# A change to a kernel

A Trainium2 kernel in Tile. Each change is traced through the code before it is run; then its result is given, and at the end why.

## The inputs

From the reference program:

~~~python
D_MODEL = 1024
BATCH = 1
SEQ = 1024
DEPTH = 1
DEC_BATCH = 8
DEC_SEQ = 4
PAST_LEN = 8192
PAGE_SIZE = 128
D_MIX = D_MODEL
A_HEADS = 4
A_HEAD_DIM = D_MIX // 16
A_WIDTH = A_HEADS * A_HEAD_DIM
A_CHUNK = 128
B_HEADS = 8
B_KEY_DIM = D_MIX // 16
B_VAL_DIM = D_MIX // 16
B_KEY_WIDTH = B_HEADS * B_KEY_DIM
B_WIDTH = B_HEADS * B_VAL_DIM
B_CHUNK = 16
C_WIDTH = D_MIX // 4
C_CONV = 31
D_FF = 4 * D_MODEL
N_IN = 2 * A_WIDTH + 2 * B_KEY_WIDTH + 2 * B_WIDTH + 2 * C_WIDTH
EPS = 1e-6
kernel_name = "hybrid_gmlp_hgrn2_conformer_adaln_step"
_first_inputs = setup_inputs
_narrow_inputs = setup_inputs
~~~

The reference program's inputs, by name, type and shape:

~~~text
x_prompt: float32 [1, 1024, 1024]
x_sample: float32 [8, 4, 1024]
state_hgrn: float32 [1, 8, 8, 64, 64]
state_conv: float32 [1, 8, 30, 256]
c_prompt: float32 [1, 1024]
c_sample: float32 [8, 1024]
w_ada: float32 [1, 1024, 6144]
b_ada: float32 [1, 6144]
g_pre_mix: float32 [1, 1024]
g_post_mix: float32 [1, 1024]
g_pre_mlp: float32 [1, 1024]
g_post_mlp: float32 [1, 1024]
w_in: float32 [1, 1024, 3072]
a_ln_g: float32 [1, 256]
a_ln_b: float32 [1, 256]
a_w_s: float32 [1, 4, 128, 128]
a_b_s: float32 [1, 4, 128]
b_lb: float32 [1, 512]
b_gn_g: float32 [1, 512]
c_w_dw: float32 [1, 31, 256]
c_b_dw: float32 [1, 256]
c_ln_g: float32 [1, 256]
c_ln_b: float32 [1, 256]
w_out: float32 [1, 1024, 1024]
w_up: float32 [1, 1024, 4096]
w_down: float32 [1, 4096, 1024]
~~~

## The kernel

This version passes the check below. Parts that the changes do not touch are left out, as marked.

~~~python
from contextlib import ExitStack
import concourse.bass as bass
import concourse.tile as tile
from concourse import mybir
from concourse._compat import with_exitstack
F32 = mybir.dt.float32
F32R = mybir.dt.float32r
I32 = mybir.dt.int32
AF = mybir.ActivationFunctionType
ALU = mybir.AluOpType
NCH = 3
CW = 352
NT = NCH * CW
NP = 1024
NS = 32
EPS = 1e-6
N_E = 16
T_GROUP = 3.57
V_BADA, V_GPM, V_GOM, V_GPL, V_GOL, V_GN, V_WDW, V_BDW, V_LNG, V_LNB, V_LB = (
    0, 48, 56, 64, 72, 80, 84, 146, 148, 150, 152)
V_N = 156
K_ID, K_ONE, K_BLK, K_MEAN, K_EPS, K_N = 0, 128, 256, 384, 512, 513
M_C64, M_TRIL, M_S4, M_SEQ, M_N = 0, 64, 192, 224, 232
class Metered:
    def __init__(self, eng, price, credit, key):
        self._eng, self._price, self._credit, self._key = eng, price, credit, key
    def __getattr__(self, op):
        f = getattr(self._eng, op)
        def call(**kw):
            out = kw["out"]
            n = 1
            for x in out.shape[1:]:
                n *= x
            self._credit[self._key] -= self._price(op, n, kw)
            return f(**kw)
        return call
def dve_price(op, n, kw):
    if op == "reciprocal":
        return 0.1 + n * 6.25e-3
    if op in ("tensor_scalar", "tensor_copy"):
        return 0.07 + n * 0.55e-3
    return 0.07 + n * 1.04e-3
def act_price(op, n, kw):
    return 0.1 + n * 0.83e-3
def pe_price(op, n, kw):
    if op == "transpose":
        return 0.11
    x = kw["lhsT"]
    if x.dtype == F32R:
        return 0.0
    p, m = x.shape[0], x.shape[1]
    if p == 128 and m > 64:
        return max(0.21, n * 1.68e-3)
    return max(0.03, n * 0.5e-3 if m <= 32 else n * 0.9e-3)
@with_exitstack
def trunk_kernel(ctx: ExitStack, tc: tile.TileContext, xT, cT, wada0, wada, vec, cst, msk, win, wout, wup,
# ... lines 57 to 59 left out
    credit = {"dve": 0.0, "act": 0.0, "pe": 0.0}
    PE = Metered(nc.tensor, pe_price, credit, "pe")
    ACT = Metered(nc.scalar, act_price, credit, "act")
    DVE = Metered(nc.vector, dve_price, credit, "dve")
    POOL, SP = nc.gpsimd, nc.sync
    cp = ctx.enter_context(tc.tile_pool(name="cp", bufs=1))
    wp = ctx.enter_context(tc.tile_pool(name="wp", bufs=2))
    hp = ctx.enter_context(tc.tile_pool(name="hp", bufs=6))
    ep = ctx.enter_context(tc.tile_pool(name="ep", bufs=N_E))
    sp = ctx.enter_context(tc.tile_pool(name="sp", bufs=3))
    pm = ctx.enter_context(tc.tile_pool(name="pm", bufs=3, space=bass.MemoryType.PSUM))
    pb = ctx.enter_context(tc.tile_pool(name="pb", bufs=5, space=bass.MemoryType.PSUM))
    dp = ctx.enter_context(tc.tile_pool(name="dp", bufs=1, space=bass.MemoryType.DRAM))
    mixer = ExitStack()
    mp = mixer.enter_context(tc.tile_pool(name="mp", bufs=1))
    def r(ap):
        return ap.bitcast(F32R)
    def full(name):
        return ep.tile([128, NT], F32, tag="e", name=name)
    held = [0]
    def drop(n=1):
        held[0] -= n
    def room(n=1):
        return held[0] + n <= N_E
    def e(name):
        while not room():
            step(T_GROUP)
        held[0] += 1
        return full(name)
    def e3(name):
        return ep.tile([128, 3, CW], F32, tag="e", name=name)
    def rs(name):
        return sp.tile([128, 512], F32, tag="rs", name=name)
    def bank(name):
        return pb.tile([128, 512], F32, tag="b", name=name)
    queues = {"first": [], "recur": [], "stage": [], "ada": [], "conv": []}
    due = dict.fromkeys(queues, 0.0)
    clock = [0.0]
    def add_task(kind, gen):
        queues[kind].append(gen)
    def step(t):
        clock[0] += t
        for k in ("dve", "act"):
            credit[k] = min(credit[k] + t, t)
        credit["pe"] = min(0.45 * t, 1.7)
        again = True
        while again:
            again = False
            for kind, q in queues.items():
                if q and due[kind] <= clock[0] and min(credit.values()) > 0:
                    try:
                        due[kind] = clock[0] + (next(q[0]) or 0.0)
                    except StopIteration:
                        q.pop(0)
                    again = True
                    break
    def finish():
        while any(queues.values()):
            step(T_GROUP)
    cst_t = cp.tile([128, K_N], F32, name="cst_t")
    SP.dma_start(out=cst_t, in_=cst)
    csT = mp.tile([128, 8, 32], F32, name="csT")
    SP.dma_start(out=csT, in_=cT)
    vec_t = cp.tile([128, V_N], F32, name="vec_t")
    SP.dma_start(out=vec_t, in_=vec)
    msk_t = cp.tile([128, M_N], I32, name="msk_t")
    ident = cst_t[:, K_ID:K_ID + 128]
    ones = cst_t[:, K_ONE:K_ONE + 128]
    blk = cst_t[:, K_BLK:K_BLK + 128]
    mean256 = cst_t[:, K_MEAN:K_MEAN + 128]
    eps = cst_t[:, K_EPS:K_EPS + 1]
    def vc(o, n):
        return vec_t[:, o:o + n]
    jobs = []
    ready = []
# ... lines 135 to 156 left out
    raws = []
    def fetch():
        if jobs:
            src, shape = jobs.pop(0)
            raw = wp.tile(shape, F32, tag="raw", name="raw", bufs=3)
            SP.dma_start(out=raw, in_=src)
            raws.append((raw, shape))
    def split_next():
        if not raws:
            fetch()
        if not raws:
            return
        raw, shape = raws.pop(0)
        n_w[0] += 1
        pool = wpools[n_w[0] % len(wpools)]
        hi = pool.tile(shape, F32, tag="whi", name="whi")
        lo = pool.tile(shape, F32, tag="wlo", name="wlo")
        ACT.copy(out=r(hi), in_=raw)
        DVE.tensor_tensor(out=r(lo), in0=raw, in1=hi, op=ALU.subtract)
        ready.append((hi, lo))
        while jobs and len(raws) < 2:
            fetch()
    def weights():
        while not ready:
            split_next()
        w = ready.pop(0)
        while len(ready) < len(wpools) // 3 + 1 and (raws or jobs):
            split_next()
        return w
    def product(ps, w, xs, nk, first=True, last=True):
        hi, lo = w
        for k in range(nk):
            xh, xl = xs(k)
            a, b = first and k == 0, last and k == nk - 1
            PE.matmul(out=ps, lhsT=r(hi(k)), rhs=r(xh), start=a, stop=False)
            PE.matmul(out=ps, lhsT=r(hi(k)), rhs=r(xl), start=False, stop=False)
            PE.matmul(out=ps, lhsT=r(lo(k)), rhs=r(xh), start=False, stop=b)
    def pm_tile():
        return pm.tile([128, CW], F32, tag="m", name="pmt")
    mod = cp.tile([128, 48, 9], F32, name="mod")
    scT = mp.tile([128, 8, 32], F32, name="scT")
    def add_bada(pt, m, n):
        sp_ = 8 if n == 2 else 4
        DVE.tensor_tensor(
            out=mod[:, m:m + sp_ * n, :].rearrange("p (v i) n -> p v i n", v=n)[:, :, 0:4, :], in0=pt,
            in1=vc(V_BADA + m, sp_ * n).rearrange("p (v i o) -> p v i o", v=n, o=1)[:, :, 0:4, :].to_broadcast(
                [128, n, 4, 9]), op=ALU.add)
    def ada_load(j):
        ts = []
        for kk in range(4):
            raw = ep.tile([128, 2, 512], F32, tag="e", name="rawada")
            SP.dma_start(out=raw, in_=wada0[j, kk])
            ts.append(raw)
        return ts
    def ada_product(raws, sb):
        ps = pb.tile([128, 128], F32, tag="b", name="adaps")
        for kk in range(4):
            for k2 in range(2):
                for g in range(4):
                    PE.matmul(out=ps[32 * g:32 * g + 32, :], lhsT=scT[:, 2 * kk + k2, :],
                              rhs=raws[kk][:, k2, g * 128:g * 128 + 128], start=(kk + k2 == 0),
                              stop=(kk == 3 and k2 == 1), skip_group_check=True)
        ACT.copy(out=sb, in_=ps)
    def ada_turn(sb, half):
        pt = pb.tile([128, 2, 128], F32, tag="b", name="adapt")
        for jj in range(2):
            PE.transpose(out=pt[:, jj, :], in_=sb[:, jj, :], identity=ident)
        add_bada(pt.rearrange("p v (i n) -> p v i n", n=32)[:, :, :, 0:9], 4 * half, 2)
        DVE.scalar_tensor_tensor(out=G1[:, 4 * half:4 * half + 4, :], in0=mod[:, 8 + 4 * half:12 + 4 * half, :],
                                 scalar=1.0, in1=bc9(V_GPM)[:, 4 * half:4 * half + 4, :], op0=ALU.add, op1=ALU.mult)
    def ada(q):
        ps = bank("adaps")
        for k in range(8):
            while not room(4):
                yield 2.0
            raws = [e("rawada") for h2 in range(2)]
            for h2 in range(2):
                SP.dma_start(out=raws[h2][:, 0:1024], in_=wada[q - 1, k, h2])
            yield 7.0
            for j in range(4):
                PE.matmul(out=ps[32 * j:32 * j + 32, :], lhsT=scT[:, k, :],
                          rhs=raws[j // 2][:, (j % 2) * 512:(j % 2) * 512 + 512],
                          start=(k == 0), stop=(k == 7), skip_group_check=True)
            drop(2)
            yield
        while not room(3):
            yield 2.0
        sb = e("adasb")
        ACT.copy(out=sb[:, 0:512], in_=ps)
        yield 3.0
        pt = pb.tile([128, 4, 128], F32, tag="b", name="adapt")
        for i in range(4):
            PE.transpose(out=pt[:, i, :], in_=sb[:, i * 128:(i + 1) * 128], identity=ident)
        add_bada(pt.rearrange("p i (j n) -> p j i n", n=32)[:, :, :, 0:9], 16 * q, 4)
        drop()
        yield
    def bc9(o):
        return vc(o, 8).rearrange("p (k o) -> p k o", o=1).to_broadcast([128, 8, 9])
    def scale_vec(v, o, name):
        t = cp.tile([128, 8, 9], F32, name=name)
        DVE.scalar_tensor_tensor(out=t, in0=mod[:, 8 * v:8 * v + 8, :], scalar=1.0, in1=bc9(o),
                                 op0=ALU.add, op1=ALU.mult)
        return t
    def gate_vec(v, o, name):
        t = cp.tile([128, 8, 9], F32, name=name)
        DVE.tensor_tensor(out=t, in0=mod[:, 8 * v:8 * v + 8, :], in1=bc9(o), op=ALU.mult)
        return t
    KK = ((0, 3), (3, 3), (6, 2))
    def rstd_tile(name):
        return sp.tile([128, CW], F32, tag="rstd", name=name, bufs=2)
    def rstd_from(ps):
        t = rstd_tile("rstd")
        ACT.activation(out=t, in_=ps, func=AF.Sqrt, scale=1.0 / 1024, bias=eps)
        DVE.reciprocal(out=t, in_=t)
        return t
    def sum_squares(src, box):
        sq = hc("sq")
        for kk, (k0, n) in enumerate(KK):
# ... lines 275 to 280 left out
        ps = pb.tile([128, CW], F32, tag="b", name="stps")
        PE.matmul(out=ps, lhsT=ones, rhs=sq[:, 0, :], start=True, stop=True)
        box.append(rstd_from(ps))
        yield
    def seqs(ap):
        n = ap.shape[1]
        return ap[:, :, 1:9].rearrange("p k (b o) -> p k b o", o=1).to_broadcast([128, n, 8, 4])
    def b4(ap):
        return ap.rearrange("p k (b t) -> p k b t", t=4)
    def normed(c, src, rstd, G):
        w = CW if c < 2 else CW - NS
        for kk, (k0, n) in enumerate(KK):
            t = src(kk)
            for i in range(n):
                DVE.scalar_tensor_tensor(out=t[:, i, 0:w], in0=t[:, i, 0:w], scalar=G[:, k0 + i, 0:1],
                                         in1=rstd[:, 0:w], op0=ALU.mult, op1=ALU.mult)
            if c == 2:
                DVE.tensor_tensor(out=t[:, 0:n, w:], in0=t[:, 0:n, w:], in1=rep(rstd[:, w:], n), op=ALU.mult)
                DVE.tensor_tensor(out=b4(t[:, 0:n, w:]), in0=b4(t[:, 0:n, w:]), in1=seqs(G[:, k0:k0 + n, :]),
                                  op=ALU.mult)
            yield kk
    def modulated(c, src, rstd, G, sh, hi, lo):
        w = CW if c < 2 else CW - NS
        for kk in normed(c, src, rstd, G):
# ... lines 305 to 321 left out
            yield
    def rep(ap, n):
        return ap.rearrange("p (o t) -> p o t", o=1).to_broadcast([ap.shape[0], n, ap.shape[1]])
    def hc(name):
        return hp.tile([128, 8, CW], F32, tag="c", name=name)
    def load3(src, name):
        ts = []
        for kk, (k0, n) in enumerate(KK):
            t = e3(f"{name}{kk}")
            SP.dma_start(out=t[:, 0:n, :], in_=src[:, k0:k0 + n, :])
            ts.append(t)
        return lambda kk: ts[kk][:, 0:KK[kk][1], :]
    ACT.activation(out=scT, in_=csT, func=AF.Sigmoid)
    DVE.tensor_tensor(out=scT, in0=scT, in1=csT, op=ALU.mult)
    xs_in = [load3(xT[c], f"x{c}_") for c in range(NCH)]
    for c in range(NCH):
        ps = pb.tile([128, CW], F32, tag="b", name="stps")
        sq = hc("sq")
        for kk, (k0, n) in enumerate(KK):
            ACT.activation(out=sq[:, k0:k0 + n, :], in_=xs_in[c](kk), func=AF.Square)
        for k in range(8):
            PE.matmul(out=ps, lhsT=ones, rhs=sq[:, k, :], start=(k == 0), stop=(k == 7))
        rstd = rstd_from(ps)
        for kk, (k0, n) in enumerate(KK):
            DVE.tensor_tensor(out=xs_in[c](kk), in0=xs_in[c](kk), in1=rep(rstd, n), op=ALU.mult)
    G1 = cp.tile([128, 8, 9], F32, name="G1")
    ada_sb = ep.tile([128, 2, 2, 128], F32, tag="e", name="ada_sb")
    for jj in range(2):
        ada_product(ada_load(2 * jj), ada_sb[:, 0, jj, :])
    w_first = [weights()]
    w_first.append(ready.pop(0))
    ada_raw = ada_load(1)
    SP.dma_start(out=msk_t, in_=msk)
    h = [(hc(f"h{c}hi"), hc(f"h{c}lo")) for c in range(NCH)]
    sh1 = mod[:, 0:8, :]
    def first_h(k, c):
        w = CW if c < 2 else CW - NS
        u = xs_in[c](k // 3)[:, k % 3, :]
        hi, lo = h[c][0][:, k, :], h[c][1][:, k, :]
        if k % 2:
            ACT.activation(out=u[:, 0:w], in_=u[:, 0:w], func=AF.Identity, scale=G1[:, k, 0:1], bias=sh1[:, k, 0:1])
        else:
            DVE.tensor_scalar(out=u[:, 0:w], in0=u[:, 0:w], scalar1=G1[:, k, 0:1], scalar2=sh1[:, k, 0:1],
                              op0=ALU.mult, op1=ALU.add)
        if c == 2:
            us = u[:, w:].rearrange("p (b t) -> p b t", t=4)
            for v, op in ((G1, ALU.mult), (sh1, ALU.add)):
                DVE.tensor_tensor(out=us, in0=us, in1=v[:, k, 1:9].rearrange("p (b o) -> p b o", o=1).to_broadcast(
                    [128, 8, 4]), op=op)
        ACT.copy(out=r(hi), in_=u)
        DVE.tensor_tensor(out=r(lo), in0=u, in1=hi, op=ALU.subtract)
    def first_blocks(evacs):
        pss = [[pm_tile() for c in range(NCH)], [pb.tile([128, CW], F32, tag="b", name="pmt2") for c in range(NCH)]]
        raw = ada_raw
        for k in range(8):
            if k % 4 == 0:
                ada_turn(ada_sb[:, k // 4], k // 4)
            if k in (2, 3):
                ada_product(raw, ada_sb[:, 1, k - 2, :])
                raw = ada_load(3) if k == 2 else None
            for c in range(NCH):
                first_h(k, c)
                for m in range(2):
                    hi, lo = w_first[m]
                    product(pss[m][c], (lambda i: hi[:, k, :], lambda i: lo[:, k, :]),
                            lambda i: (h[c][0][:, k, :], h[c][1][:, k, :]), 1, k == 0, k == 7)
        for m in range(2):
            for c in range(NCH):
                evacs[m](c, pss[m][c])
                step(T_GROUP / 3)
    wT = mp.tile([128, 4, 128], F32, name="wT")
    wTs = mp.tile([32, 4, 32], F32, name="wTs")
    aw_t = ep.tile([128, 4, 128], F32, tag="e", name="aw_t")
    aws_t = mp.tile([32, 4, 32], F32, name="aws_t")
    SP.dma_start(out=aw_t, in_=aw)
    SP.dma_start(out=aws_t, in_=aws)
    POOL.memset(wT, 0.0)
    POOL.memset(wTs, 0.0)
    DVE.copy_predicated(out=wT, mask=rep(msk_t[:, M_TRIL:M_TRIL + 128], 4), data=aw_t)
    DVE.copy_predicated(out=wTs, mask=rep(msk_t[0:32, M_TRIL:M_TRIL + 32], 4), data=aws_t)
    lbw = cp.tile([128, 4, 4], F32, name="lbw")
    lb, omlb, lse, lsr = (lbw[:, i, :] for i in range(4))
    DVE.tensor_tensor(out=lse, in0=vc(V_LB, 4), in1=vc(V_LB, 4), op=ALU.subtract)
    ACT.activation(out=lse, in_=lse, func=AF.Exp)
    DVE.reciprocal(out=lsr, in_=lse)
    DVE.tensor_tensor(out=lse, in0=lse, in1=lsr, op=ALU.mult)
    DVE.tensor_tensor(out=lb, in0=lse, in1=lse, op=ALU.subtract)
    DVE.tensor_scalar(out=omlb, in0=lb, scalar1=-1.0, scalar2=1.0, op0=ALU.mult, op1=ALU.add)
    def in_block(evac):
        hi, lo = weights()
        for c in range(NCH):
            ps = pm_tile()
            product(ps, (lambda k: hi[:, k, :], lambda k: lo[:, k, :]),
                    lambda k: (h[c][0][:, k, :], h[c][1][:, k, :]), 8)
            evac(c, ps)
            step(T_GROUP)
    def ch(t, c):
        return t[:, c * CW:(c + 1) * CW]
    ys = [None] * 8
    cvx = []
    cvq = []
    cva = [None, None]
    cvhist = mp.tile([128, 2, 8, 34], F32, name="cvhist")
    SP.dma_start(out=cvhist[:, :, :, 0:30], in_=sconv)
# ... lines 426 to 431 left out
        SP.dma_start(out=cvp[:, j, :], in_=x[:, 1024:1054])
# ... lines 433 to 452 left out
    def conv_blocks(j):
        sg, x = e(f"cvsg{j}"), e(f"cvx{j}")
        POOL.memset(x[:, 0:30], 0.0)
        cvx.append(x)
        def ev_gate(c, ps):
            ACT.activation(out=ch(sg, c), in_=ps, func=AF.Sigmoid)
        def ev_a(c, ps):
            w = CW if c < 2 else CW - NS
            DVE.tensor_tensor(out=x[:, 30 + c * CW:30 + c * CW + w], in0=ps[:, 0:w],
                              in1=sg[:, c * CW:c * CW + w], op=ALU.mult)
            if c == 2:
                DVE.tensor_tensor(out=cvhist[:, j, :, 30:34], in0=ps[:, w:].rearrange("p (b t) -> p b t", t=4),
                                  in1=sg[:, NP:].rearrange("p (b t) -> p b t", t=4), op=ALU.mult)
        if j:
            in_block(ev_gate)
            in_block(ev_a)
            SP.dma_start(out=cvs, in_=cvhist[:, :, :, 4:34])
        else:
            first_blocks((ev_gate, ev_a))
        drop()
        add_task("conv", conv_taps(j))
    def conv_tail():
        while not room(3):
            yield 2.0
        sq = [e(f"y{6 + j}") for j in range(2)]
        yield 4.0
        for c in range(NCH):
            mu = pb.tile([128, CW], F32, tag="b", name="cmu")
# ... lines 481 to 487 left out
        for c in range(NCH):
            vv = pb.tile([128, CW], F32, tag="b", name="cvv")
# ... lines 490 to 507 left out
    d1 = mp.tile([128, NT], F32, name="d1")
    POOL.memset(d1, 0.0)
    at_s = mp.tile([64, 32], F32, name="at_s")
    POOL.memset(at_s, 0.0)
    vx = mp.tile([64, 8, 64], F32, name="vx")
    POOL.memset(vx, 0.0)
    hg_o = mp.tile([128, 4, 64], F32, name="hg_o")
    def starts(t):
        return (t[:, 0:NP].rearrange("p (a i) -> p a i", i=16)[:, :, 0:1],
                t[:, NP:].rearrange("p (a i) -> p a i", i=4)[:, :, 0:1])
    kq_free = [0]
    qq_free = [0]
    def pair_blocks(p):
        st = {"f": e("f")}
        sts.append(st)
        def ev_f(c, ps):
            ACT.activation(out=ch(st["f"], c), in_=ps, func=AF.Sigmoid)
        in_block(ev_f)
        add_task("stage", stage(p, st))
        q = e("q")
        def ev_q(c, ps):
            sg = rs("sgq")[:, 0:CW]
            ACT.activation(out=sg, in_=ps, func=AF.Sigmoid)
            DVE.scalar_tensor_tensor(out=ch(q, c), in0=ps, scalar=0.125, in1=sg, op0=ALU.mult, op1=ALU.mult)
        in_block(ev_q)
        st["q"] = q
        vf = e("vf")
        def ev_i(c, ps):
            ACT.copy(out=ch(vf, c), in_=ps)
        in_block(ev_i)
        st["vf"] = vf
        add_task("recur", recur(p, st))
    def gate_block(p):
        gq = e("gq")
        def ev_g(c, ps):
            sg = rs("sgg")[:, 0:CW]
            ACT.activation(out=sg, in_=ps, func=AF.Sigmoid)
            DVE.tensor_tensor(out=ch(gq, c), in0=ps, in1=sg, op=ALU.mult)
        in_block(ev_g)
        sts[p]["g"] = gq
    sts = []
    def stage(p, st):
        TT = DVE.tensor_tensor
# ... lines 551 to 554 left out
        kq = e("k")
# ... lines 556 to 560 left out
        P = f
        DVE.tensor_tensor_scan(out=P, data0=f, data1=d1, initial=0.0, op0=ALU.mult, op1=ALU.add)
# ... lines 563 to 568 left out
        dec = mp.tile([128, 80], F32, tag="dec", name="dec", bufs=2)
        T16 = P[:, 0:NP].rearrange("p (a s i) -> p a s i", s=2, i=16)[:, :, :, 15]
        D32, D64, rTa = dec[:, 0:32], dec[:, 32:48], dec[:, 48:80]
        DVE.reciprocal(out=rTa, in_=T16[:, :, 0])
# ... lines 573 to 575 left out
        def bc(ap, n):
            return ap.rearrange("p a (s o) -> p a s o", o=1).to_broadcast([128, 16, 2, n])
        def bc1(ap, n):
            return ap.rearrange("p (a o) -> p a o", o=1).to_broadcast([128, ap.shape[1], n])
        AB = lambda t, half: t[:, :, 0::2, 16 * half:16 * half + 16]
# ... lines 581 to 588 left out
        KQ = mp.tile([128, 1536], F32, tag="kq", name="KQ")
        K64 = KQ[:, 0:NP].rearrange("p (a s i) -> p a s i", s=2, i=32)
        KA = KQ[:, NP:].rearrange("p (a i) -> p a i", i=32)
# ... lines 592 to 597 left out
        kps = mp.tile([128, NS], F32, tag="kps", name="kps", bufs=2)
        TT(out=kps.rearrange("p (b t) -> p b t", t=4), in0=kq[:, NP:].rearrange("p (b t) -> p b t", t=4),
           in1=bc1(Ts, 4), op=ALU.mult)
        Tsc = mp.tile([128, 8], F32, tag="Tsc", name="Tsc", bufs=2)
        DVE.tensor_copy(out=Tsc, in_=Ts)
        st.update(kq=kq, KQ=KQ, kps=kps, Tsc=Tsc, dec=dec)
# ... lines 604 to 607 left out
        QQ = mp.tile([128, 16, 3, 32], F32, tag="qq", name="QQ")
# ... lines 609 to 621 left out
    def by_head(out, ps, i):
        for hh in range(2):
            for x in range(2):
                ACT.copy(out=out[64 * hh:64 * hh + 64, 8 * i + x:8 * i + 8:2, :],
                         in_=ps[64 * x:64 * x + 64, :, 64 * hh:64 * hh + 64])
    def sample_by_head(out, src):
        ps = pb.tile([32, 128], F32, tag="b", name="shps")
        PE.transpose(out=ps, in_=src, identity=ident)
        for hh in range(2):
            ACT.copy(out=out[32 * hh:32 * hh + 32, :], in_=ps[:, 64 * hh:64 * hh + 64])
    def expand(vs):
        DVE.copy_predicated(
            out=vx, mask=msk_t[0:64, M_SEQ:M_SEQ + 8].rearrange("p (b o) -> p b o", o=1).to_broadcast([64, 8, 64]),
            data=vs.rearrange("p (o v) -> p o v", o=1).to_broadcast([64, 8, 64]))
    def recur(p, st):
        s0t = mp.tile([128, 8, 64], F32, tag="s0", name="s0t")
        SP.dma_start(out=s0t, in_=s0[:, p])
        vf = st.pop("vf")
        vt = vf[:, 0:NP].rearrange("p (b v) -> p b v", v=64)
        for i in range(2):
            ps = pb.tile([128, 4, 128], F32, tag="b", name="vtps")
# ... lines 643 to 647 left out
        vs = mp.tile([64, 64], F32, tag="vs", name="vs", bufs=2)
# ... lines 649 to 653 left out
        KQ, k2, dec, kps, Tsc = st["KQ"], st["kq"], st["dec"], st["kps"], st["Tsc"]
        D64 = dec[:, 32:48]
        kt = KQ[:, 0:NP].rearrange("p (b v) -> p b v", v=64)
        for i in range(2):
            ps = pb.tile([128, 4, 128], F32, tag="b", name="ktps")
# ... lines 659 to 663 left out
        ks = mp.tile([64, 64], F32, tag="ks", name="ks", bufs=2)
# ... lines 665 to 670 left out
        sc = [pb.tile([128, 8, 64], F32, tag="b", name=f"sc{i}") for i in range(2)]
# ... lines 672 to 682 left out
        scs = pb.tile([64, 32], F32, tag="b", name="scs")
# ... lines 684 to 692 left out
        DVE.copy_predicated(out=at_s, mask=msk_t[0:64, M_S4:M_S4 + 32], data=scs)
        yield
        us = [pb.tile([128, 8, 64], F32, tag="b", name=f"us{i}") for i in range(2)]
# ... lines 696 to 703 left out
        S = q2[:, 0:NP].rearrange("p (b v) -> p b v", v=64)
# ... lines 705 to 713 left out
        ob = [pb.tile([128, 8, 64], F32, tag="b", name=f"ob{i}") for i in range(2)]
# ... lines 715 to 731 left out
        oo, sq = k2, vf
# ... lines 733 to 740 left out
        uss = pb.tile([128, 8, 64], F32, tag="b", name="uss")
# ... lines 742 to 744 left out
        os_ = pb.tile([128, NS], F32, tag="b", name="os_")
# ... lines 746 to 757 left out
        DVE.tensor_tensor(out=s0t, in0=s0t, in1=uss, op=ALU.add)
# ... lines 759 to 762 left out
        for c in range(NCH):
            ps = pb.tile([128, CW], F32, tag="b", name="gnps")
# ... lines 765 to 778 left out
    def gmlp():
        vt = []
        vts = mp.tile([32, 256], F32, name="gvts")
        rows = e("rows")[:, 0:768].rearrange("p (a v) -> p a v", v=128)
        SP.dma_start(out=rows, in_=arows)
        lnb_t = rows[:, 0:4, :].rearrange("p (a j) v -> p a (j v)", a=2)
        absb_t = rows[:, 4:6, :]
        mv = mp.tile([128, 9, 2], F32, name="gmv")
        bst = mp.tile([128, 9, 6], F32, name="gbst")
# ... lines 788 to 790 left out
            def ev_v(c, ps):
                ACT.activation(out=ch(vf, c), in_=ps, func=AF.Gelu)
            in_block(ev_v)
            vfs.append(vf)
        def by_token():
# ... lines 796 to 798 left out
            for g0 in range(0, 8, 2):
                ps = pb.tile([128, 2, 256], F32, tag="b", name="gvps")
# ... lines 801 to 810 left out
            ps = pb.tile([32, 256], F32, tag="b", name="gvsps")
# ... lines 812 to 837 left out
        us = []
        def mix(j):
            if True:
                y = us[j]
                ys[j] = y
                for i in range(2):
                    ps = pb.tile([128, 4, 128], F32, tag="b", name="gmps")
                    for g in range(4):
                        for hh in range(2):
                            PE.matmul(out=ps[64 * hh:64 * hh + 64, g, :],
                                      lhsT=vt[i][:, g, 128 * j + 64 * hh:128 * j + 64 * hh + 64],
                                      rhs=wT[:, 2 * j + hh, :], start=True, stop=True, skip_group_check=True)
                    yv = y[:, 512 * i:512 * i + 512]
                    t = rs("gmt").rearrange("p (g t) -> p g t", t=128)
                    DVE.tensor_tensor(out=t, in0=ps, in1=rep(absb_t[:, j, :], 4), op=ALU.add)
                    DVE.tensor_tensor(out=yv, in0=yv, in1=t.rearrange("p g t -> p (g t)"), op=ALU.mult)
                    yield
                ps = pb.tile([128, NS], F32, tag="b", name="gmsp")
                for hh in range(2):
                    PE.matmul(out=ps[64 * hh:64 * hh + 64, :],
                              lhsT=vts[:, 128 * j + 64 * hh:128 * j + 64 * hh + 64],
                              rhs=wTs[:, 2 * j + hh, :], start=True, stop=True, skip_group_check=True)
                yv = y[:, NP:]
                t = mp.tile([128, 8, 4], F32, tag="gmts", name="gmts")
                DVE.tensor_tensor(out=t, in0=ps.rearrange("p (b t) -> p b t", t=4),
                                  in1=rep(absb_t[:, j, 0:4], 8), op=ALU.add)
                DVE.tensor_tensor(out=yv, in0=yv, in1=t.rearrange("p b t -> p (b t)"), op=ALU.mult)
                drop(3 * j)
                yield
        for j in range(2):
            u = e(f"gu{j}")
            def ev_u(c, ps):
                ACT.activation(out=ch(u, c), in_=ps, func=AF.Gelu)
            in_block(ev_u)
            us.append(u)
            add_task("first", mix(j))
    conv_blocks(0)
    add_task("ada", ada(1))
    add_task("ada", ada(2))
    for p in range(4):
        pair_blocks(p)
        if p == 0:
            conv_blocks(1)
        gate_block(p)
    gmlp()
    finish()
    mixer.close()
    e2 = ctx.enter_context(tc.tile_pool(name="e2", bufs=5))
    w2 = ctx.enter_context(tc.tile_pool(name="w2", bufs=1))
# ... lines 887 to 891 left out
    x1d = dp.tile([NCH, 128, 8, CW], F32, name="x1d")
    h2 = [None] * NCH
    ysp = [None] * NCH
    def split_y(c):
        hi, lo = hc(f"yh{c}"), hc(f"yl{c}")
        for k in (6, 7, 2, 3, 4, 0, 1, 5):
            y = ch(ys[k], c)
            ACT.copy(out=r(hi[:, k, :]), in_=y)
            DVE.tensor_tensor(out=r(lo[:, k, :]), in0=y, in1=hi[:, k, :], op=ALU.subtract)
            yield
        ysp[c] = lambda k: (hi[:, k, :], lo[:, k, :])
    def blocks_of(ts):
        return lambda kk: ts[kk][:, 0:KK[kk][1], :], lambda m: ts[m // 3][:, m % 3, :]
    def extra(name):
        return e2.tile([128, 3, CW], F32, tag="e2", name=name)
    def after_mix(c, src):
        box = []
        for d in sum_squares(src, box):
            yield d
        for kk in normed(c, src, box.pop(), Go1):
            k0, n = KK[kk]
            xr = extra("xr")
            SP.dma_start(out=xr[:, 0:n, :], in_=xT[c][:, k0:k0 + n, :])
            yield 3.0
            DVE.tensor_tensor(out=src(kk), in0=src(kk), in1=xr[:, 0:n, :], op=ALU.add)
            POOL.dma_start(out=x1d[c, :, k0:k0 + n, :], in_=src(kk))
            yield
        for d in sum_squares(src, box):
            yield d
        hi, lo = hc(f"h2{c}hi"), hc(f"h2{c}lo")
        for d in modulated(c, src, box.pop(), G2, sh2, hi, lo):
            yield d
        h2[c] = (hi, lo)
    add_task("first", split_y(0))
    finish()
    for c in range(NCH):
        src, o = blocks_of([(e3 if c < 2 else extra)(f"o{c}") for kk in KK])
        while ysp[c] is None:
            step(T_GROUP)
        for m in range(8):
            hi, lo = weights()
            ps = pm_tile()
            product(ps, (lambda k: hi[:, k, :], lambda k: lo[:, k, :]), ysp[c], 8)
            ACT.copy(out=o(m), in_=ps)
            step(T_GROUP)
            if m == 4 and c < 2:
                add_task("first", split_y(c + 1))
        add_task("recur", after_mix(c, src))
    acc = [None] * NCH
    def up_group(w, a, c):
        hi, lo = w
        ps = pm_tile()
        product(ps, (lambda k: hi[:, k, :], lambda k: lo[:, k, :]),
                lambda k: (h2[c][0][:, k, :], h2[c][1][:, k, :]), 8)
        ah, al = a
        t = rs("relu")[:, 0:CW]
        ACT.activation(out=t, in_=ps, func=AF.Relu)
        s2 = rs("rsq")[:, 0:CW]
        DVE.tensor_tensor(out=s2, in0=t, in1=t, op=ALU.mult)
        ACT.activation(out=r(ch(ah, c)), in_=t, func=AF.Square)
        DVE.tensor_tensor(out=r(ch(al, c)), in0=s2, in1=ch(ah, c), op=ALU.subtract)
        step(T_GROUP)
    def down_group(w, mm, m, acts, c, j):
        hi, lo = w
        ps = pm_tile()
        product(ps, (lambda k: hi[:, mm, k, :], lambda k: lo[:, mm, k, :]),
                lambda k: (ch(acts[k][0], c), ch(acts[k][1], c)), 4)
        a = acc[c][1](m)
        if j == 0:
            ACT.copy(out=a, in_=ps)
        else:
            DVE.tensor_tensor(out=a, in0=a, in1=ps, op=ALU.add)
        step(T_GROUP / 2)
    def after_ff(c):
        src = acc[c][0]
        x1 = hc("x1")
        SP.dma_start(out=x1, in_=x1d[c])
        box = []
        for d in sum_squares(src, box):
            yield d
        for kk in normed(c, src, box.pop(), Go2):
            k0, n = KK[kk]
            DVE.tensor_tensor(out=src(kk), in0=src(kk), in1=x1[:, k0:k0 + n, :], op=ALU.add)
            SP.dma_start(out=yT[c, :, k0:k0 + n, :], in_=src(kk))
            yield
    for j in range(8):
        acts = [(full("ah"), full("al")) for f in range(4)]
        if j == 0:
            for cs in ((0, 1), (2,)):
                for c in cs:
                    while h2[c] is None:
                        step(T_GROUP)
                    for f in range(4):
                        up_group(weights(), acts[f], c)
                if cs[0] == 0:
                    for c in range(NCH):
                        acc[c] = blocks_of([(extra if (c, kk) == (2, 2) else e3)("acc") for kk in range(3)])
                for m2 in range(4):
# ... lines 990 to 1015 left out
_OUTS = [
# ... lines 1017 to 1019 left out
def _pack(f):
    import numpy as np
    def by_feature(v):
        return np.asarray(v).reshape(-1, 128).T
    def blocks(w):
        k, m = w.shape
        return w.reshape(k // 128, 128, m // 128, 128).transpose(2, 1, 0, 3)
# ... lines 1027 to 1032 left out
    c[1:9] = f["c_sample"]
    a["cT"] = c.reshape(32, 8, 128).transpose(2, 1, 0)
    wa = f["w_ada"][0]
    a["wada0"] = wa[:, 0:2048].reshape(4, 2, 128, 4, 512).transpose(3, 0, 2, 1, 4)
    a["wada"] = wa[:, 2048:].reshape(8, 128, 2, 2, 1024).transpose(2, 0, 3, 1, 4)
    a["vec"] = np.concatenate([
        by_feature(f["b_ada"][0]), by_feature(f["g_pre_mix"][0]), by_feature(f["g_post_mix"][0]),
# ... lines 1040 to 1053 left out
    msk = z((128, M_N), np.int32)
# ... lines 1055 to 1073 left out
    aws = z((8, 4, 4, 8, 4), np.float32)
# ... lines 1075 to 1078 left out
    bias = f["a_b_s"][0].reshape(2, 2, 128).transpose(1, 0, 2)
    a["arows"] = np.concatenate([np.broadcast_to(rows, (128, 4, 128)), np.repeat(bias, 64, axis=0)], axis=1)
    return {k: np.ascontiguousarray(v) for k, v in a.items()}
def _unpack(o):
    import numpy as np
    y = o["yT"].transpose(0, 3, 2, 1).reshape(NT, 1024)
    return (
        np.ascontiguousarray(y[0:NP]).reshape(1, NP, 1024),
        np.ascontiguousarray(y[NP:]).reshape(8, 4, 1024),
        np.ascontiguousarray(o["hgp"].reshape(2, 64, 4, 64).transpose(2, 0, 1, 3)).reshape(1, 1, 8, 64, 64),
        np.ascontiguousarray(o["hgs"].reshape(2, 64, 4, 8, 64).transpose(3, 2, 0, 1, 4)).reshape(1, 8, 8, 64, 64),
        np.ascontiguousarray(o["cvp"].transpose(2, 1, 0)).reshape(1, 1, 30, 256),
        np.ascontiguousarray(o["cvs"].transpose(2, 3, 1, 0)).reshape(1, 8, 30, 256),
        np.ascontiguousarray(o["gvs"]).reshape(1, 8, 4, 256),
    )
def kernel(**inputs):
# ... lines 1095 to 1100 left out
    for name, a in arrays.items():
        aps[name] = nc.dram_tensor(f"in_{name}", a.shape, mybir.dt.from_np(a.dtype), kind="ExternalInput").ap()
    for name, shape in _OUTS:
        aps[name] = nc.dram_tensor(f"out_{name}", shape, F32, kind="ExternalOutput").ap()
# ... lines 1105 to 1109 left out
~~~

## The check

Each version is built for the chip and then run in the instruction-level simulator with its race detector on. The run must end, and the outputs must be finite and agree with the reference within bounds. A version can fail by a data race, a semaphore race, a deadlock, NaN or inf, wrong values, a read of memory that it has not written, or a refusal by the build. The simulator fills memory that was never written with NaN and refuses most reads of bytes that still belong to an earlier tile. Tile gives a tile its slot at its first write; tiles of one tag take their slots in the order in which the code first writes them, while other ready work may be reordered; a deadlock over slots is found when the kernel is built. The race detector takes semaphore waits and drains, with what follows from them, as order. Queue order serves between TensorE's matmuls and transposes, except in the row-tile case below; on another engine it does not order a compute instruction's write after an earlier compute instruction's read, whatever the distance. It also counts as data races, when nothing orders them, two engines on one PSUM bank and 32-partition quadrant, reads included; two matmuls from different row tiles of one tiling mode into one bank and quadrant; and two Pool instructions in which different Q7 cores both read or both write the same 16 partitions, the cores being counted from each operand's start partition. A wait on an engine's compute instruction covers its earlier compute instructions. Most reads of SBUF or PSUM bytes last written under another tensor's name are refused, padding included.

## Change 1, to the kernel above

~~~diff
--- before.py
+++ after.py
@@ -83,7 +83,7 @@
         return held[0] + n <= N_E
     def e(name):
         while not room():
-            step(T_GROUP)
+            step(T_GROUP / 2)
         held[0] += 1
         return full(name)
     def e3(name):
@@ -93,20 +93,31 @@
     def bank(name):
         return pb.tile([128, 512], F32, tag="b", name=name)
     queues = {"first": [], "recur": [], "stage": [], "ada": [], "conv": []}
+    uses = {"conv": ("dve",), "ada": ("pe",)}
     due = dict.fromkeys(queues, 0.0)
-    clock = [0.0]
+    clock = [0.0, 0.0]
     def add_task(kind, gen):
-        queues[kind].append(gen)
+        def w(g, n=gen.__name__):
+            print(f"{clock[0]:8.1f} start {n}", held[0])
+            t0 = clock[0]
+            ws = 0
+            for d in g:
+                if d: ws += 1
+                yield d
+            print(f"{clock[0]:8.1f} end {n} took {clock[0]-t0:.1f} waits {ws}", held[0])
+        print(f"{clock[0]:8.1f} add {gen.__name__}", {k: len(v) for k, v in queues.items()})
+        queues[kind].append(w(gen))
     def step(t):
+        t += max(0.0, clock[1] - credit["pe"])
         clock[0] += t
         for k in ("dve", "act"):
-            credit[k] = min(credit[k] + t, t)
-        credit["pe"] = min(0.45 * t, 1.7)
+            credit[k] = min(credit[k] + t, t + 1.0)
+        credit["pe"] = clock[1] = min(credit["pe"] + 0.5 * t, 1.0)
         again = True
         while again:
             again = False
             for kind, q in queues.items():
-                if q and due[kind] <= clock[0] and min(credit.values()) > 0:
+                if q and due[kind] <= clock[0] and all(credit[k] > 0 for k in uses.get(kind, credit)):
                     try:
                         due[kind] = clock[0] + (next(q[0]) or 0.0)
                     except StopIteration:
@@ -114,8 +125,9 @@
                     again = True
                     break
     def finish():
+        print(f"{clock[0]:8.1f} finish", {k: len(v) for k, v in queues.items()})
         while any(queues.values()):
-            step(T_GROUP)
+            step(T_GROUP / 2)
     cst_t = cp.tile([128, K_N], F32, name="cst_t")
     SP.dma_start(out=cst_t, in_=cst)
     csT = mp.tile([128, 8, 32], F32, name="csT")
@@ -191,39 +203,49 @@
             PE.matmul(out=ps, lhsT=r(hi(k)), rhs=r(xh), start=a, stop=False)
             PE.matmul(out=ps, lhsT=r(hi(k)), rhs=r(xl), start=False, stop=False)
             PE.matmul(out=ps, lhsT=r(lo(k)), rhs=r(xh), start=False, stop=b)
+    def product8(ps, w, xs):
+        hi, lo = w
+        product(ps, (lambda k: hi[:, k, :], lambda k: lo[:, k, :]), xs, 4, True, False)
+        step(T_GROUP / 2)
+        product(ps, (lambda k: hi[:, k + 4, :], lambda k: lo[:, k + 4, :]), lambda k: xs(k + 4), 4, False, True)
     def pm_tile():
         return pm.tile([128, CW], F32, tag="m", name="pmt")
     mod = cp.tile([128, 48, 9], F32, name="mod")
     scT = mp.tile([128, 8, 32], F32, name="scT")
-    def add_bada(pt, m, n):
-        sp_ = 8 if n == 2 else 4
-        DVE.tensor_tensor(
-            out=mod[:, m:m + sp_ * n, :].rearrange("p (v i) n -> p v i n", v=n)[:, :, 0:4, :], in0=pt,
-            in1=vc(V_BADA + m, sp_ * n).rearrange("p (v i o) -> p v i o", v=n, o=1)[:, :, 0:4, :].to_broadcast(
-                [128, n, 4, 9]), op=ALU.add)
-    def ada_load(j):
-        ts = []
-        for kk in range(4):
-            raw = ep.tile([128, 2, 512], F32, tag="e", name="rawada")
-            SP.dma_start(out=raw, in_=wada0[j, kk])
-            ts.append(raw)
-        return ts
-    def ada_product(raws, sb):
+    def add_bada(pt, m, n, nb):
+        at = lambda t: t.rearrange("p (v i) n -> p v i n", v=n)[:, :, 0:nb, :]
+        e_ = m + 8 * n if nb < 8 and m + 8 * n <= 48 else m + nb * n
+        DVE.tensor_tensor(out=at(mod[:, m:e_, :]), in0=pt,
+                          in1=at(vc(V_BADA + m, e_ - m).rearrange("p (k o) -> p k o", o=1)).to_broadcast(
+                              [128, n, nb, 9]), op=ALU.add)
+    def ada_load(s):
+        at = []
+        if s % 2 == 0:
+            ts = [(full("rawada")[:, 0:1024].rearrange("p (k n) -> p k n", n=512), 2) for i in range(4)]
+        else:
+            ts = [(mp.tile([128, 3, 512], F32, tag=tag, name="rawada"), 3) for tag in ("kq", "qq")]
+            ts.append((full("rawada")[:, 0:1024].rearrange("p (k n) -> p k n", n=512), 2))
+        k0 = 0
+        for t, n in ts:
+            SP.dma_start(out=t, in_=wada0[s, :, k0:k0 + n, :])
+            at += [t[:, i, :] for i in range(n)]
+            k0 += n
+        return at
+    def ada_first(raws):
         ps = pb.tile([128, 128], F32, tag="b", name="adaps")
-        for kk in range(4):
-            for k2 in range(2):
-                for g in range(4):
-                    PE.matmul(out=ps[32 * g:32 * g + 32, :], lhsT=scT[:, 2 * kk + k2, :],
-                              rhs=raws[kk][:, k2, g * 128:g * 128 + 128], start=(kk + k2 == 0),
-                              stop=(kk == 3 and k2 == 1), skip_group_check=True)
+        for k in range(8):
+            for g in range(4):
+                PE.matmul(out=ps[32 * g:32 * g + 32, :], lhsT=scT[:, k, :], rhs=raws[k][:, g * 128:g * 128 + 128],
+                          start=(k == 0), stop=(k == 7), skip_group_check=True)
+        return ps
+    def ada_turn(ps, s):
+        sb = mp.tile([128, 128], F32, tag="adasb", name="adasb")
         ACT.copy(out=sb, in_=ps)
-    def ada_turn(sb, half):
-        pt = pb.tile([128, 2, 128], F32, tag="b", name="adapt")
-        for jj in range(2):
-            PE.transpose(out=pt[:, jj, :], in_=sb[:, jj, :], identity=ident)
-        add_bada(pt.rearrange("p v (i n) -> p v i n", n=32)[:, :, :, 0:9], 4 * half, 2)
-        DVE.scalar_tensor_tensor(out=G1[:, 4 * half:4 * half + 4, :], in0=mod[:, 8 + 4 * half:12 + 4 * half, :],
-                                 scalar=1.0, in1=bc9(V_GPM)[:, 4 * half:4 * half + 4, :], op0=ALU.add, op1=ALU.mult)
+        pt = pb.tile([128, 2, 2, 32], F32, tag="b", name="adapt")
+        PE.transpose(out=pt.rearrange("p v i n -> p (v i n)"), in_=sb, identity=ident)
+        add_bada(pt[:, :, :, 0:9], 2 * s, 2, 2)
+        DVE.scalar_tensor_tensor(out=G1[:, 2 * s:2 * s + 2, :], in0=mod[:, 8 + 2 * s:10 + 2 * s, :],
+                                 scalar=1.0, in1=bc9(V_GPM)[:, 2 * s:2 * s + 2, :], op0=ALU.add, op1=ALU.mult)
     def ada(q):
         ps = bank("adaps")
         for k in range(8):
@@ -247,7 +269,7 @@
         pt = pb.tile([128, 4, 128], F32, tag="b", name="adapt")
         for i in range(4):
             PE.transpose(out=pt[:, i, :], in_=sb[:, i * 128:(i + 1) * 128], identity=ident)
-        add_bada(pt.rearrange("p i (j n) -> p j i n", n=32)[:, :, :, 0:9], 16 * q, 4)
+        add_bada(pt.rearrange("p i (j n) -> p j i n", n=32)[:, :, :, 0:9], 16 * q, 4, 4)
         drop()
         yield
     def bc9(o):
@@ -334,87 +356,107 @@
     ACT.activation(out=scT, in_=csT, func=AF.Sigmoid)
     DVE.tensor_tensor(out=scT, in0=scT, in1=csT, op=ALU.mult)
     xs_in = [load3(xT[c], f"x{c}_") for c in range(NCH)]
+    x_s = mp.tile([128, 8, NS], F32, tag="s0", name="x_s")
+    SP.dma_start(out=x_s, in_=xT[2, :, :, CW - NS:])
+    ada_raw = ada_load(0)
+    fetch()
+    fetch()
+    ada_next = ada_load(1)
+    SP.dma_start(out=msk_t, in_=msk)
+    sqs = [hc(f"sq{c}") for c in range(NCH)]
     for c in range(NCH):
-        ps = pb.tile([128, CW], F32, tag="b", name="stps")
-        sq = hc("sq")
         for kk, (k0, n) in enumerate(KK):
-            ACT.activation(out=sq[:, k0:k0 + n, :], in_=xs_in[c](kk), func=AF.Square)
+            ACT.activation(out=sqs[c][:, k0:k0 + n, :], in_=xs_in[c](kk), func=AF.Square)
+    pss = [pb.tile([128, CW], F32, tag="b", name="stps") for c in range(NCH)]
+    for c in range(NCH):
         for k in range(8):
-            PE.matmul(out=ps, lhsT=ones, rhs=sq[:, k, :], start=(k == 0), stop=(k == 7))
-        rstd = rstd_from(ps)
-        for kk, (k0, n) in enumerate(KK):
-            DVE.tensor_tensor(out=xs_in[c](kk), in0=xs_in[c](kk), in1=rep(rstd, n), op=ALU.mult)
+            PE.matmul(out=pss[c], lhsT=ones, rhs=sqs[c][:, k, :], start=(k == 0), stop=(k == 7))
+    rstds = [sp.tile([128, 512], F32, tag="rs", name="rstd")[:, 0:CW] for c in range(NCH)]
+    for c in range(NCH):
+        ACT.activation(out=rstds[c], in_=pss[c], func=AF.Sqrt, scale=1.0 / 1024, bias=eps)
+    for c in range(NCH):
+        DVE.reciprocal(out=rstds[c], in_=rstds[c])
+    DVE.tensor_tensor(out=x_s, in0=x_s, in1=rep(rstds[2][:, CW - NS:], 8), op=ALU.mult)
     G1 = cp.tile([128, 8, 9], F32, name="G1")
-    ada_sb = ep.tile([128, 2, 2, 128], F32, tag="e", name="ada_sb")
-    for jj in range(2):
-        ada_product(ada_load(2 * jj), ada_sb[:, 0, jj, :])
-    w_first = [weights()]
-    w_first.append(ready.pop(0))
-    ada_raw = ada_load(1)
-    SP.dma_start(out=msk_t, in_=msk)
+    split_next()
+    split_next()
+    w_first = [ready.pop(0) for m in range(2)]
     h = [(hc(f"h{c}hi"), hc(f"h{c}lo")) for c in range(NCH)]
     sh1 = mod[:, 0:8, :]
     def first_h(k, c):
         w = CW if c < 2 else CW - NS
-        u = xs_in[c](k // 3)[:, k % 3, :]
-        hi, lo = h[c][0][:, k, :], h[c][1][:, k, :]
-        if k % 2:
-            ACT.activation(out=u[:, 0:w], in_=u[:, 0:w], func=AF.Identity, scale=G1[:, k, 0:1], bias=sh1[:, k, 0:1])
-        else:
-            DVE.tensor_scalar(out=u[:, 0:w], in0=u[:, 0:w], scalar1=G1[:, k, 0:1], scalar2=sh1[:, k, 0:1],
-                              op0=ALU.mult, op1=ALU.add)
-        if c == 2:
-            us = u[:, w:].rearrange("p (b t) -> p b t", t=4)
-            for v, op in ((G1, ALU.mult), (sh1, ALU.add)):
-                DVE.tensor_tensor(out=us, in0=us, in1=v[:, k, 1:9].rearrange("p (b o) -> p b o", o=1).to_broadcast(
-                    [128, 8, 4]), op=op)
+        u = xs_in[c](k // 3)[:, k % 3, 0:w]
+        hi, lo = h[c][0][:, k, 0:w], h[c][1][:, k, 0:w]
+        DVE.scalar_tensor_tensor(out=u, in0=u, scalar=G1[:, k, 0:1], in1=rstds[c][:, 0:w], op0=ALU.mult, op1=ALU.mult)
+        ACT.activation(out=r(hi), in_=u, func=AF.Identity, bias=sh1[:, k, 0:1], scale=1.0)
+        DVE.scalar_tensor_tensor(out=r(lo), in0=u, scalar=sh1[:, k, 0:1], in1=hi, op0=ALU.add, op1=ALU.subtract)
+    def first_h_sample(k, n):
+        u = x_s[:, k:k + n, :]
+        hi, lo = h[2][0][:, k:k + n, CW - NS:], h[2][1][:, k:k + n, CW - NS:]
+        DVE.tensor_tensor(out=b4(u), in0=b4(u), in1=seqs(G1[:, k:k + n, :]), op=ALU.mult)
+        DVE.tensor_tensor(out=b4(u), in0=b4(u), in1=seqs(sh1[:, k:k + n, :]), op=ALU.add)
         ACT.copy(out=r(hi), in_=u)
         DVE.tensor_tensor(out=r(lo), in0=u, in1=hi, op=ALU.subtract)
     def first_blocks(evacs):
         pss = [[pm_tile() for c in range(NCH)], [pb.tile([128, CW], F32, tag="b", name="pmt2") for c in range(NCH)]]
-        raw = ada_raw
-        for k in range(8):
-            if k % 4 == 0:
-                ada_turn(ada_sb[:, k // 4], k // 4)
-            if k in (2, 3):
-                ada_product(raw, ada_sb[:, 1, k - 2, :])
-                raw = ada_load(3) if k == 2 else None
+        def products(k):
             for c in range(NCH):
-                first_h(k, c)
                 for m in range(2):
                     hi, lo = w_first[m]
                     product(pss[m][c], (lambda i: hi[:, k, :], lambda i: lo[:, k, :]),
                             lambda i: (h[c][0][:, k, :], h[c][1][:, k, :]), 1, k == 0, k == 7)
+        raws, after = ada_raw, ada_next
+        ps = ada_first(raws)
+        for s in range(4):
+            ada_turn(ps, s)
+            for c in range(NCH):
+                if c == 2:
+                    first_h_sample(2 * s, 2)
+                first_h(2 * s, c)
+            products(2 * s)
+            for c in range(NCH):
+                first_h(2 * s + 1, c)
+            if s < 3:
+                raws, after = after, ada_load(s + 2) if s < 2 else None
+                ps = ada_first(raws)
+            products(2 * s + 1)
+        credit.update(dve=0.0, act=0.0, pe=0.0)
         for m in range(2):
             for c in range(NCH):
                 evacs[m](c, pss[m][c])
                 step(T_GROUP / 3)
     wT = mp.tile([128, 4, 128], F32, name="wT")
     wTs = mp.tile([32, 4, 32], F32, name="wTs")
-    aw_t = ep.tile([128, 4, 128], F32, tag="e", name="aw_t")
     aws_t = mp.tile([32, 4, 32], F32, name="aws_t")
-    SP.dma_start(out=aw_t, in_=aw)
-    SP.dma_start(out=aws_t, in_=aws)
     POOL.memset(wT, 0.0)
     POOL.memset(wTs, 0.0)
-    DVE.copy_predicated(out=wT, mask=rep(msk_t[:, M_TRIL:M_TRIL + 128], 4), data=aw_t)
-    DVE.copy_predicated(out=wTs, mask=rep(msk_t[0:32, M_TRIL:M_TRIL + 32], 4), data=aws_t)
+    def masked_aw():
+        aw_t = e("aw_t")
+        SP.dma_start(out=aw_t[:, 0:512], in_=aw.rearrange("p h t -> p (h t)"))
+        SP.dma_start(out=aws_t, in_=aws)
+        yield 5.0
+        DVE.copy_predicated(out=wT, mask=rep(msk_t[:, M_TRIL:M_TRIL + 128], 4),
+                            data=aw_t[:, 0:512].rearrange("p (h t) -> p h t", h=4))
+        DVE.copy_predicated(out=wTs, mask=rep(msk_t[0:32, M_TRIL:M_TRIL + 32], 4), data=aws_t)
+        drop()
+        yield
     lbw = cp.tile([128, 4, 4], F32, name="lbw")
     lb, omlb, lse, lsr = (lbw[:, i, :] for i in range(4))
-    DVE.tensor_tensor(out=lse, in0=vc(V_LB, 4), in1=vc(V_LB, 4), op=ALU.subtract)
-    ACT.activation(out=lse, in_=lse, func=AF.Exp)
-    DVE.reciprocal(out=lsr, in_=lse)
-    DVE.tensor_tensor(out=lse, in0=lse, in1=lsr, op=ALU.mult)
-    DVE.tensor_tensor(out=lb, in0=lse, in1=lse, op=ALU.subtract)
-    DVE.tensor_scalar(out=omlb, in0=lb, scalar1=-1.0, scalar2=1.0, op0=ALU.mult, op1=ALU.add)
+    def lower_bound():
+        DVE.tensor_tensor(out=lse, in0=vc(V_LB, 4), in1=vc(V_LB, 4), op=ALU.subtract)
+        ACT.activation(out=lse, in_=lse, func=AF.Exp)
+        DVE.reciprocal(out=lsr, in_=lse)
+        DVE.tensor_tensor(out=lse, in0=lse, in1=lsr, op=ALU.mult)
+        DVE.tensor_tensor(out=lb, in0=lse, in1=lse, op=ALU.subtract)
+        DVE.tensor_scalar(out=omlb, in0=lb, scalar1=-1.0, scalar2=1.0, op0=ALU.mult, op1=ALU.add)
+        yield
     def in_block(evac):
-        hi, lo = weights()
+        w = weights()
         for c in range(NCH):
             ps = pm_tile()
-            product(ps, (lambda k: hi[:, k, :], lambda k: lo[:, k, :]),
-                    lambda k: (h[c][0][:, k, :], h[c][1][:, k, :]), 8)
+            product8(ps, w, lambda k: (h[c][0][:, k, :], h[c][1][:, k, :]))
             evac(c, ps)
-            step(T_GROUP)
+            step(T_GROUP / 2)
     def ch(t, c):
         return t[:, c * CW:(c + 1) * CW]
     ys = [None] * 8
@@ -871,6 +913,7 @@
             in_block(ev_u)
             us.append(u)
             add_task("first", mix(j))
+    add_task("first", lower_bound())
     conv_blocks(0)
     add_task("ada", ada(1))
     add_task("ada", ada(2))
@@ -878,6 +921,8 @@
         pair_blocks(p)
         if p == 0:
             conv_blocks(1)
+        if p == 1:
+            add_task("first", masked_aw())
         gate_block(p)
     gmlp()
     finish()
@@ -927,22 +972,20 @@
     for c in range(NCH):
         src, o = blocks_of([(e3 if c < 2 else extra)(f"o{c}") for kk in KK])
         while ysp[c] is None:
-            step(T_GROUP)
+            step(T_GROUP / 2)
         for m in range(8):
-            hi, lo = weights()
+            w = weights()
             ps = pm_tile()
-            product(ps, (lambda k: hi[:, k, :], lambda k: lo[:, k, :]), ysp[c], 8)
+            product8(ps, w, ysp[c])
             ACT.copy(out=o(m), in_=ps)
-            step(T_GROUP)
+            step(T_GROUP / 2)
             if m == 4 and c < 2:
                 add_task("first", split_y(c + 1))
         add_task("recur", after_mix(c, src))
     acc = [None] * NCH
     def up_group(w, a, c):
-        hi, lo = w
         ps = pm_tile()
-        product(ps, (lambda k: hi[:, k, :], lambda k: lo[:, k, :]),
-                lambda k: (h2[c][0][:, k, :], h2[c][1][:, k, :]), 8)
+        product8(ps, w, lambda k: (h2[c][0][:, k, :], h2[c][1][:, k, :]))
         ah, al = a
         t = rs("relu")[:, 0:CW]
         ACT.activation(out=t, in_=ps, func=AF.Relu)
@@ -950,7 +993,7 @@
         DVE.tensor_tensor(out=s2, in0=t, in1=t, op=ALU.mult)
         ACT.activation(out=r(ch(ah, c)), in_=t, func=AF.Square)
         DVE.tensor_tensor(out=r(ch(al, c)), in0=s2, in1=ch(ah, c), op=ALU.subtract)
-        step(T_GROUP)
+        step(T_GROUP / 2)
     def down_group(w, mm, m, acts, c, j):
         hi, lo = w
         ps = pm_tile()
@@ -980,7 +1023,7 @@
             for cs in ((0, 1), (2,)):
                 for c in cs:
                     while h2[c] is None:
-                        step(T_GROUP)
+                        step(T_GROUP / 2)
                     for f in range(4):
                         up_group(weights(), acts[f], c)
                 if cs[0] == 0:
@@ -1033,7 +1076,7 @@
     c[1:9] = f["c_sample"]
     a["cT"] = c.reshape(32, 8, 128).transpose(2, 1, 0)
     wa = f["w_ada"][0]
-    a["wada0"] = wa[:, 0:2048].reshape(4, 2, 128, 4, 512).transpose(3, 0, 2, 1, 4)
+    a["wada0"] = wa[:, 0:2048].reshape(8, 128, 2, 4, 2, 128).transpose(3, 1, 0, 2, 4, 5).reshape(4, 128, 8, 512)
     a["wada"] = wa[:, 2048:].reshape(8, 128, 2, 2, 1024).transpose(2, 0, 3, 1, 4)
     a["vec"] = np.concatenate([
         by_feature(f["b_ada"][0]), by_feature(f["g_pre_mix"][0]), by_feature(f["g_post_mix"][0]),
~~~

### Trace

1. The diff in order.
 - `e()`, `finish()` and the `while` waits: step by `T_GROUP / 2`.
 - `uses`, a two-entry `clock`, the `add_task` wrapper with prints, and `step`: host-side pacing only.
 - `product8`: splits an 8-slice product into two halves with a `step` between them; PSUM tag "m".
 - `add_bada`: new parameter `nb` and a new end index `e_` into `mod` [128, 48, 9] and `vec_t`.
 - `ada_load`, `ada_first`, `ada_turn`: tags "e", "kq", "qq", a new tag "adasb", PSUM tag "b".
 - `ada(q)`: calls `add_bada(..., 16 * q, 4, 4)`.
 - Prologue: `x_s` in tag "s0", three `sqs`, three `rstds` in tag "rs", early `fetch()`.
 - `first_h`, `first_h_sample`, `first_blocks`: h built in new pieces.
 - `masked_aw`, `lower_bound`: now tasks.
 - `in_block`, the out loop and `up_group`: use `product8`.
 - `_pack`: a new `wada0` layout.

2. Pacing. Can `step` stop making progress? With pe credit c below `clock[1]`, t grows by the shortfall and c gains half of the new t. For c = -2 and `clock[1]` = 1, t = 1.785 + 3 = 4.785, so the new c is min(-2 + 2.39, 1) = 0.39. Credits recover, so pacing alone does not stall.

3. `product8`. The first half has k = 0..3 with first=True, last=False; the second uses `xs(k + 4)` with first=False, last=True. `start` is set at k = 0 only and `stop` at k = 7 only. The `step` in between may emit other matmuls, but these take their own tiles. A live PSUM tile shares no bank with another, so a `start` there cannot clear this group's bits.

4. `wada0` layout. `reshape(8, 128, 2, 4, 2, 128)` gives axes k, p, v, s, i, n, and the transpose gives s, p, k, (v i n), i.e. [4, 128, 8, 512]. `ada_first` puts g = 2v + i at partitions 32g. The transpose yields `pt[:, v, i, 0:32]`, as `ada_turn` reads it. The layouts agree.

5. Slots at the start. Tag "e": 9 x tiles, 4 from `ada_load(0)`, 1 from `ada_load(1)` make 14 of 16. `ada_load(2)` needs 4 and is written after `ada_first(raws)` for s = 0 in code order. Two slots are free, and the four raws of load 0 free theirs after that product, which depends on nothing later. `ada_load(3)` reuses "kq" and "qq" (1536 floats, the size of `KQ` and `QQ`) after load 1's product, emitted at the end of s = 0. Slots come from a free pool, so no cycle appears.

6. PSUM tag "b", 5 slots. The three `stps` end with the Sqrt reads. After that 3 `pmt2` plus one `adaps` plus one `adapt` make 5. The next `adaps` is written after the earlier pair's last readers in code order, so this fits.

7. `first_h`. u becomes x·G1·rstd, hi is the rounded u + sh1, lo is u + sh1 - hi. For c == 2 columns 0:320 come from `first_h` and 320:352 from `first_h_sample(2 * s, 2)`, which covers slices 2s and 2s+1 before `products(2 * s)`. x_s is scaled by `rep(rstds[2][:, CW - NS:], 8)` first. Every h byte has a writer.

8. `add_bada` in the first part. `ada_turn(ps, s)` gives m = 2s, n = 2, nb = 2, and m + 8n = 2s + 16 ≤ 48, so `e_ = 2s + 16`. With v = 2 each v spans 8 columns and 0:2 are kept: columns 2s, 2s+1, 8+2s, 9+2s. Over s = 0..3 columns 0..15 are all written. This call is right.

9. `add_bada` from `ada(q)`: does the same `e_` suit n = 4, nb = 4? The line is `e_ = m + 8 * n if nb < 8 and m + 8 * n <= 48 else m + nb * n`.
 - q = 2: m = 32, 32 + 32 = 64 > 48, so `e_ = 48`, four columns per v: columns 32..47, as in the old code.
 - q = 1: m = 16, 16 + 32 = 48 ≤ 48 is true, so `e_ = 48` and each v spans 8 columns. With `[:, :, 0:nb, :]` the written columns are 16..19, 24..27, 32..35, 40..43.
 - The old call had `sp_ = 4` for n = 4, giving 16..31. The `wada` packing and the matmul groups of `ada` are unchanged, so chunk 4j + i still belongs at column 16 + 4j + i.
 Shapes still match ([128, 4, 4, 9] on all sides, 32 bias columns available), so the build has nothing to refuse here.

10. Consequence. Columns 20..23 and 28..31 of `mod` now have no writer: step 8 covers 0..15, q = 2 covers 32..47, and no other printed line writes `mod`. Columns 24..27 hold the chunks meant for 20..23; q = 2, queued behind q = 1, overwrites 32..35 and 40..43. `mod` comes from pool `cp` (bufs=1, own name), so those bytes are not a recycled tile's and start as NaN.

11. Who reads them? `scale_vec` and `gate_vec` read `mod[:, 8 * v:8 * v + 8, :]`. Lines 887 to 891, where the second part's vectors are built, are left out. `after_mix` uses `Go1`, `G2` and `sh2`; the six vectors of 8 columns leave the mixer gate at 16..23 and the second shift at 24..31, both with holes. The DVE multiply by `bc9(o)` carries NaN from columns 20..23 into the gate, and `normed` multiplies o by it, hence x1 and `yT`.

12. `masked_aw` calls `e("aw_t")` inside a task with no `room` test. If `held` is 16 at that point, the nested `step` would call `next` on the generator already running, a Python error at build. The count depends on drops in `stage`, `recur` and `conv_taps`, which are left out. It stays possible, not shown.

13. Space. "adasb" adds 512 bytes per partition. Printed pools in bytes: ep 67584, hp 67584, wp 28672, sp 8960, cp about 6592, mp about 32512 before the change, together 211904. The new sum is 212416. The Trainium skill's SBUF page gives about 208 KiB usable (about 212,800), so it fits by about 400 on the printed tiles; unprinted ones cannot be added, so this stays open.

14. Weighing. Steps 12 and 13 are possible build refusals without proof. Step 9 is certain on every schedule: half of the q = 1 modulation columns are misplaced, and eight columns are read unwritten. With never-written memory filled with NaN, the expected first sign is NaN in the mixer gate, on the way to the outputs. A label of unwritten read is the nearest alternative. The version is forecast to fail by NaN.

Verdict before the run: it produces NaN or inf (chance of passing: 4 in 100).

### Result

The version read memory that it had not written, or went out of bounds.

~~~text
RuntimeError: Attempt to read data for sbuf tensor mod_90 (id: 10) accessed memory that's partially uninitialized
~~~

## Trying a fix

Step 9 found this fault; its unwritten columns 20..23 of `mod` are the bytes behind "partially uninitialized" in tensor `mod_90`. The repair must give n = 4 a span of `nb` columns and keep 8 for n = 2, so the choice belongs in `e_`.

~~~diff
--- before.py
+++ after.py
@@ -215,5 +215,5 @@
     def add_bada(pt, m, n, nb):
         at = lambda t: t.rearrange("p (v i) n -> p v i n", v=n)[:, :, 0:nb, :]
-        e_ = m + 8 * n if nb < 8 and m + 8 * n <= 48 else m + nb * n
+        e_ = m + (8 if n == 2 else nb) * n
         DVE.tensor_tensor(out=at(mod[:, m:e_, :]), in0=pt,
                           in1=at(vc(V_BADA + m, e_ - m).rearrange("p (k o) -> p k o", o=1)).to_broadcast(
~~~

With n = 4 the end is m + 16, so q = 1 writes 16..31 and q = 2 writes 32..47; n = 2 keeps its end of 2s + 16. All 48 columns have a writer. The written shape is unchanged, so prices and emission order stay, and the message comes from a run already past the build, which answers steps 12 and 13. Remaining risk: a race or wrong value after the first read of `mod`'s holes, perhaps in an unprinted part. Chance of passing: 84 in 100.

The patched version passed the check.

The pass confirms that the holes in `mod` were the fault, and the forecast's "All 48 columns have a writer" holds; the patched version was not run on a chip. The patch cures it: each chunk again lands in its own column, and no overlap or part of the change is given up. `masked_aw` still deserves a `room` test before `e("aw_t")`; the pass covers this schedule only.

## Why change 1 failed

The deciding rule, refusing a read of memory that was never written, comes from the check. Before the change `sp_` was 4 for n = 4, so each group of four followed the last without a gap and the bound 48 played no part. A chip would be harmed too (not run): by the code, eight columns would hold leftover SBUF bytes, and columns 24..27 another group's values.

The trace in hindsight. Step 9 decided the case by working the bound out for q = 1 and q = 2. The forecast of the first sign was wrong: step 14 expected "NaN in the mixer gate" and ranked an unwritten read second, while the simulator refused the read of `mod` itself. Step 11 is false for the same reason in "carries NaN from columns 20..23 into the gate": the read was refused, so no NaN went on to x1 or `yT`.

Step 14 is also false in "half of the q = 1 modulation columns are misplaced": only 16..19 land correctly, so 12 of 16 are misplaced. Step 5 is false in "Two slots are free": `conv_blocks(0)` first writes its "e" tile with `POOL.memset(x[:, 0:30], 0.0)` before `first_blocks`, so the printed tiles take 15 of 16 slots when `ada_load(2)` is reached. Its finding of no cycle still holds, since the patched version keeps that order.

Step 11 leaned on left-out lines for its readers. The run reached a read, so the open doubts of steps 12 and 13, a nested `e("aw_t")` and the space, did not stop the build. The patched version still has `masked_aw` and "adasb" unchanged.

To carry over. When a helper that several callers share starts deriving a stride from a bound, work the condition out for every caller and list the columns each one writes against those later read.
